# A change to a kernel

A Trainium2 kernel in raw Bass. Each change is traced through the code before it is run; then its result is given, and at the end why.

## The inputs

From the reference program:

~~~python
D_MODEL = 2048
BATCH = 1
SEQ = 256
DEPTH = 1
GLA_HEADS = 4
GLA_KW = D_MODEL // 2
GLA_VW = D_MODEL
GLA_DK = GLA_KW // GLA_HEADS
GLA_DV = GLA_VW // GLA_HEADS
GATE_RANK = 16
GATE_NORM = 16.0
CHUNK = 64
CONV_W = D_MODEL
CONV_K = 3
FFN_HIDDEN = 4 * D_MODEL
EPS = 1e-6
_WIDTHS = (GLA_KW, GLA_KW, GLA_VW, GLA_VW, GATE_RANK, CONV_W, CONV_W, CONV_W, D_MODEL, D_MODEL)
IN_COLS = GLA_KW * 2 + GLA_VW * 2 + GATE_RANK + CONV_W * 3 + D_MODEL * 2
HEAD_DIM = 64
MIX_WIDTH = D_MODEL
N_HEADS_A = (MIX_WIDTH // 2) // HEAD_DIM
N_HEADS_B = (MIX_WIDTH // 2) // HEAD_DIM
WIDTH_A = N_HEADS_A * HEAD_DIM
WIDTH_B = N_HEADS_B * HEAD_DIM
IN_WIDTH = 4 * WIDTH_A + 4 * WIDTH_B
DILATED_CONFIGS = ((128, 1), (512, 4), (2048, 16))
NUM_BUCKETS = 32
T5_MAX_DISTANCE = 1024
GRID_W = 64
NA_ROWS = 8
NA_COLS = 16
NA_COL_BLOCKS = GRID_W // NA_COLS
NA_KEY_COLS = 2 * NA_COLS
DEEPNORM_ALPHA = (2.0 * DEPTH) ** 0.25
DEEPNORM_BETA = (8.0 * DEPTH) ** -0.25
LN_EPS = 1e-5
def setup_inputs(seed=0):
    out = dict(first_inputs(seed))
    for name, value in second_inputs(seed + 1).items():
        if name != "x":
            out[name + "_2"] = value
    return out
def setup_inputs(seed=0):
    import zlib
    import numpy as np
    out = dict(_drawn_inputs(seed))
    spreads = {}
    factors = {'b_gate': 8.0,
     'g_gla_norm': 8.0,
     'g_ffn': 3.442,
     'g_final': 2.777,
     't5_bias_2': 8.0,
     'na_rpb_2': 5.137,
     'ln_bias_2': 2.84}
    for name, (base, spread) in spreads.items():
        noise = np.random.default_rng([zlib.crc32(name.encode()), seed]).standard_normal(out[name].shape)
        drawn = base * np.exp(spread * noise) if base else spread * noise
        out[name] = jnp.asarray(drawn.astype(out[name].dtype))
    for name, factor in factors.items():
        out[name] = (out[name] * factor).astype(out[name].dtype)
    return out
~~~

## The kernel

This version passes the check below. Parts that the changes do not touch are left out, as marked.

~~~python
import numpy as np
import concourse.bass as bass
from concourse import mybir
from contextlib import ExitStack
D = 2048
EPS = 1e-6
LN_EPS = 1e-5
ALPHA = 2.0 ** 0.25
G_MIX, B_GATE, G_GLA, CONV, G_FFN, G_FIN = 0, 16, 24, 28, 76, 92
UNITS = ([("q", j) for j in range(2)] + [("k", j) for j in range(2)] + [("v", j) for j in range(4)]
         + [("ga", j) for j in range(4)] + [("r", j) for j in range(4)] + [("ya", j) for j in range(4)]
         + [(n, j) for j in range(4) for n in ("cc", "cx", "cb")]
         + [("gb", j) for j in range(4)] + [("yb", j) for j in range(4)] + [("wo", j) for j in range(4)]
         + [(n, 4 * q + j) for q in range(4) for n in ("up", "down") for j in range(4)]
         + [(n, g) for g in range(4) for n in ("q2", "k2", "v2")]
         + [("y", g) for g in range(4)] + [("out", j) for j in range(4)])
UI = {key: u for u, key in enumerate(UNITS)}
NS = 4 * len(UNITS)
LATER = {"q": ("turn_qk",), "k": ("turn_qk",), "r": ("turn_r",), "cx": ("turn_cx", "conv0", "conv1"), "cb": ("mul_cb",),
         "yb": ("turn_yb",), "wo": ("turn_wo",), "up": ("turn_up",), "q2": ("none", "turn_qk2"),
         "k2": ("turn_qk2",), "y": ("none", "turn_y")}
LEVELS = (128, 64, 32, 16, 8, 4, 2, 1)
def spans(m):
    if m == 0:
        return [(2, 0, 128)]
    return [(0, 0, 0), (1, 128, 128)]
def jobs(s):
    out = []
    if s in (1, 2):
# ... lines 30 to 49 left out
        out.append(("logsig", 0))
    if s == 22:
        out.append(("scan", 0))
    if s == 23:
        out.append(("gram", -1))
    if 24 <= s < 40:
        m = (s - 24) // 2
        if s % 2 == 0:
            out.append(("land", m - 1))
            out.append(("level", m))
        else:
            out.append(("gram", m))
    if s == 40:
        out.append(("land", 7))
    if 39 <= s < 43:
        out.append(("split_v", s - 39))
    if s == 40:
        out.append(("split_sc", 0))
    if 41 <= s < 45:
        out.append(("mix", s - 41))
    if s == 45:
        out.append(("ro", 0))
    if s == 305:
        out.append(("fetch_gf", 0))
# ... lines 74 to 99 left out
        out.append(("post", s // 4))
    return out
def side_uses(job, a):
    if job in ("t5", "lr", "lr_turn", "lr_back"):
        return [(job,)]
    if job == "gate":
        return [(job, b) for b in range(4)]
    if job == "gram":
        return [(job, a, i) for i in range(len(spans(a)))]
    if job == "mix":
        return [(job, a, t) for t in range(2)]
    if job.startswith("turn") or job == "mul_cb":
        return [("turn", a, b) for b in range(2)]
    if job == "att":
        if a % 2:
            return [("values", (a - 3) // 2)] if a >= 3 else []
        return ([("probs", a - 2), ("probs", a - 1)] if a >= 2 else []) \
            + ([("scores", a), ("scores", a + 1)] if a < 32 else [])
    return []
def tmp_use(job, a):
    if job == "post" and UNITS[a][0] in ("q", "k", "r", "cc", "cb", "yb", "up", "q2", "k2", "y"):
        return [a]
    if job in ("turn_wo", "turn_x2"):
        return [a]
    return []
SN = {}
TN = {}
def number():
    order = [("vg",)] + [("x", g, b) for g in range(4) for b in range(2)] + [("vr",)]
    tmps = []
    for s in range(NS):
        for job, a in jobs(s):
            order += side_uses(job, a)
            tmps += tmp_use(job, a)
    for n, key in enumerate(order):
        SN[key] = n
    for n, u in enumerate(tmps):
        TN[u] = n
    return tmps
TMPS = number()
def two_block_program(nc, T, C, out):
    f32 = mybir.dt.float32
    f32r = mybir.dt.float32r
    u8 = mybir.dt.uint8
    ALU = mybir.AluOpType
    ACT = mybir.ActivationFunctionType
    AX = mybir.AxisListType
    ctx = ExitStack()
    with ctx:
        KB = 1024
# ... lines 150 to 156 left out
        def at(name, reg, off, shape, dt=f32):
            return nc.alloc_sbuf_tensor_at(name, shape, dt, offset=region[reg] + off)
        def small(name, shape, dt=f32, bytes_=4):
            n = bytes_
            for s in shape[1:]:
                n *= s
            t = nc.alloc_sbuf_tensor_at(name, shape, dt, offset=misc[0])
            misc[0] += (n + 31) // 32 * 32
            return t
# ... lines 166 to 170 left out
        tmp = [at(f"tmp{i}", "tmp", 4 * KB * i, [128, 2, 512]) for i in range(3)]
        X0 = at("X0", "X", 0, [128, 2, D])
        QK = at("QK", "X", 0, [128, 8, 256])
        SC = at("SC", "X", 8 * KB, [128, 3, 4, 128])
        X1 = at("X1", "X", 0, [128, 2, D])
        bia = [at(f"bia{i}", "X", 2 * KB * i, [128, 2, 256]) for i in range(2)]
        Sm = [at(f"Sm{i}", "X", 4 * KB + 2 * KB * i, [128, 2, 256]) for i in range(2)]
        PT = [at(f"PT{i}", "X", 8 * KB + 2 * KB * i, [128, 2, 256], f32r) for i in range(2)]
# ... lines 179 to 185 left out
        RB = at("RB", "X", 4 * KB, [16, 7, 128])
        t5t = at("t5t", "X", 8 * KB, [32, 16])
        VR = at("VR", "Y", 12 * KB + 64, [92, 128])
        VG = at("VG", "Y", 12 * KB + 576, [16, 128])
        GA = at("GA", "Y", 0, [128, 2, D])
        YT = at("YT", "Y", 0, [128, 16, 256])
        V = at("V", "V", 0, [128, 2, D])
        zp = at("zp", "V", 0, [128, 4, 258])
        uu = at("uu", "V", 5 * KB, [128, 4, 256])
        GB = at("GB", "V", 0, [128, 2, D])
# ... lines 196 to 199 left out
        qT = at("qT", "B", 0, [128, 8, 256])
        kT = at("kT", "B", 8 * KB, [128, 8, 256])
        cum = at("cum", "B", 16 * KB, [128, 8, 256])
        DD = at("DD", "B", 24 * KB, [128, 8, 256])
        xj = at("xj", "B", 24 * KB, [128, 2, 1024])
# ... lines 205 to 207 left out
        SCh = at("SCh", "X", 0, [128, 3, 4, 128], f32r)
        SCl = at("SCl", "W", 2 * KB, [128, 3, 4, 128], f32r)
# ... lines 210 to 221 left out
        lrn = at("lrn", "W", 5 * KB, [128, 2, 16])
        ident = small("ident", [128, 128])
        lvl = small("lvl", [128, 8, 128], u8, 1)
        VT = small("VT", [128, 108])
        rstd = [small(f"rstd{i}", [128, 2]) for i in range(3)]
        ssq = [small(f"ssq{i}", [128, 2, 4]) for i in range(3)]
        sst = [small(f"sst{i}", [128, 2]) for i in range(3)]
# ... lines 229 to 236 left out
        nmu = small("nmu", [128, 2])
        lvar = small("lvar", [128, 2])
        lrs = small("lrs", [128, 2])
        assert misc[0] <= 229368, misc[0]
        acc = [[ctx.enter_context(nc.psum_tensor(f"acc{i}{t}", [128, 512], f32)) for t in range(2)] for i in range(2)]
        side = [ctx.enter_context(nc.psum_tensor(f"side{i}", [128, 512], f32)) for i in range(4)]
        t5_d = nc.dram_tensor("t5_scratch", [16, 128, 512], f32).ap()
        rb_d = nc.dram_tensor("rb_scratch", [16, 7, 64, 128], f32).ap()
        xs_d = nc.dram_tensor("x_scratch", [256, D], f32).ap()
        def sem(name):
            return ctx.enter_context(nc.semaphore(name))
# ... lines 248 to 250 left out
        s_id, s_vg, s_vr, s_c = sem("s_id"), sem("s_vg"), sem("s_vr"), sem("s_c")
# ... lines 252 to 260 left out
        s_read = [sem(f"s_read{i}") for i in range(4)]
        s_th = sem("s_th")
        s_zero = sem("s_zero")
        s_lvl, s_one, s_z, s_scz, s_z0 = (sem(n) for n in ("s_lvl", "s_one", "s_z", "s_scz", "s_z0"))
        s_sq = [sem(f"s_sq{i}") for i in range(3)]
        s_ms, s_rt, s_rstd = sem("s_ms"), sem("s_rt"), sem("s_rstd")
        s_st, s_gh, s_gl, s_lh = sem("s_st"), sem("s_gh"), sem("s_gl"), sem("s_lh")
        s_vh1, s_vl1, s_sh, s_sl = sem("s_vh1"), sem("s_vl1"), sem("s_sh"), sem("s_sl")
        s_wh, s_wl, s_as, s_g1, s_cum = sem("s_wh"), sem("s_wl"), sem("s_as"), sem("s_g1"), sem("s_cum")
        s_xd, s_er, s_kq = sem("s_xd"), sem("s_er"), sem("s_kq")
        s_rv, s_rq, s_ro, s_rx = sem("s_rv"), sem("s_rq"), sem("s_ro"), sem("s_rx")
        s_cu, s_cm, s_ch, s_cv = sem("s_cu"), sem("s_cm"), sem("s_ch"), sem("s_cv")
        s_yb, s_pq, s_xf = sem("s_yb"), sem("s_pq"), sem("s_xf")
# ... lines 274 to 278 left out
        s_dv, s_ac, s_po = sem("s_dv"), sem("s_ac"), sem("s_po")
        def full(*key):
            n = SN[key]
            return s_full[n % 4], n // 4 + 1
        def seen(*key):
            n = SN[key]
            return s_read[n % 4], n // 4 + 1
        def mm_done(u):
            return s_mm, 4 * u + 4
        def evacuated(u):
            return s_ev[u % 2], 2 * (u // 2) + 2
        def split_done(s):
            return 7 + s if s > 0 else 4
        def arrived(s):
            return s_raw[s % 3], 16 * (s // 3 + (s % 3 > 1))
        def bias_in(h):
            return s_bia[h % 2], sum(32 if i < 16 else 64 for i in range(h % 2, h + 1, 2))
        def tmp_of(u):
            return tmp[TN[u] % 3]
        def tmp_free(u):
            n = TN[u] - 3
            if n < 0:
                return s_lvl, 1
            kind, j = UNITS[TMPS[n]]
            if kind == "wo":
                return s_sq[1], 2 * j + 2
            if kind == "down":
                return s_sq[2], 2 * (j - 12) + 2
            if kind == "cc":
                return full("turn", TMPS[n] + 1, 1)
            return full("turn", TMPS[n], 1)
        def hi_lo_of(u):
            kind, j = UNITS[u]
            if kind in ("ya", "yb", "up", "q2", "k2", "v2", "y"):
                return B_hi, B_lo
            return A_hi, A_lo
# ... lines 315 to 371 left out
        def asf(ap):
            return ap.bitcast(f32)
# ... lines 374 to 377 left out
        def two(ap):
            return ap.rearrange("p (a b) -> p a b", a=2)
        def sync(e):
            def load_x(g):
                e.dma_start(X0[:, :, 512 * g:512 * g + 512], x_v[:, :, 512 * g:512 * g + 512]).then_inc(s_xin[g], 16)
            def load_half(s, i):
                e.dma_start(raw[s][:, 2 * i:2 * i + 2, :], weights(s)[:, 2 * i:2 * i + 2, :]).then_inc(s_first[s][i], 16)
# ... lines 385 to 413 left out
        def pool(e):
# ... lines 415 to 417 left out
            for name in ("b_gate", "g_gla_norm", "conv_w", "g_ffn", "g_final"):
# ... lines 419 to 425 left out
                n = a.shape[0]
                e.dma_start(VR[row:row + n, :], a).then_inc(s_vr, 16)
                row += n
            e.dma_start(tmp[2][:, :, :], C["lvl"].rearrange("p (a m) t -> p a (m t)", a=2)).then_inc(s_c, 16)
            e.dma_start(wlr[:, :, :], w_in[:, 6144:6160].rearrange("(k p) n -> p k n", p=128)).then_inc(s_c, 16)
            e.dma_start(wgu[:, :], T["w_gate_up"][0]).then_inc(s_c, 16)
            e.wait_ge(s_c, 48)
            e.tensor_copy(lvl[:, :, :], tmp[2][:, :, :].rearrange("p a (m t) -> p (a m) t", t=128)).then_inc(s_lvl, 1)
            e.memset(ones[:, :], 1.0).then_inc(s_one, 1)
            e.memset(asf(wgs[:, :]), 0.0).then_inc(s_st, 1)
            e.memset(asf(lrs3[:, :]), 0.0).then_inc(s_st, 1)
            def fetch_bias(h):
                b = h % 2
# ... lines 439 to 531 left out
        def scalar(e):
# ... lines 533 to 538 left out
            def split(s):
                r = s % 3
                e.wait_ge(*arrived(s))
                if s >= 3:
                    e.wait_ge(s_mm, s - 2)
                e.activation(whi[r][:, :, :], raw[r][:, :, :], ACT.Copy).then_inc(s_hi, 1)
            def hi_of(key, dst, b):
                n = SN[key]
                e.wait_ge(*full(*key))
                e.activation(dst[:, 2 * b:2 * b + 2, :], two(side[n % 4][:, :]), ACT.Copy).then_inc(s_th, 1)
            def hi_scaled(key, dst, col, b):
                n = SN[key]
                e.wait_ge(*full(*key))
                for j in range(2):
                    g = VT[:, col + 2 * b + j:col + 2 * b + j + 1]
                    h = e.activation(dst[:, 2 * b + j, :], side[n % 4][:, 256 * j:256 * j + 256], ACT.Copy, scale=g)
                h.then_inc(s_th, 1)
            def split_part(s, k):
                e.wait_ge(s_first[s][k // 2], 16)
                e.activation(whi[s][:, k, :], raw[s][:, k, :], ACT.Copy).then_inc(s_hi, 1)
            def turn_x(g, parts=(0, 1)):
                for b in parts:
                    hi_scaled(("x", g, b), A_hi[:, 4 * g:4 * g + 4, :], G_MIX + 4 * g, b)
            def copies(u, dst, scale):
                for b in range(2):
                    n = SN["turn", u, b]
                    e.wait_ge(*full("turn", u, b))
                    e.activation(dst[:, 2 * b:2 * b + 2, :], two(side[n % 4][:, :]), ACT.Copy,
                                 scale=scale).then_inc(s_read[n % 4], 1)
            def squares(u, i, j):
                tm = tmp_of(u)
                e.wait_ge(*evacuated(u))
                e.wait_ge(*tmp_free(u))
                for t in range(2):
                    e.activation(tm[:, t, :], X1[:, t, 512 * j:512 * j + 512], ACT.Square,
                                 accum_out=ssq[i][:, t, j:j + 1]).then_inc(s_sq[i], 1)
            def root(n):
                e.wait_ge(s_ms, n + 1)
                e.activation(sst[n][:, :], sst[n][:, :], ACT.Sqrt).then_inc(s_rt, 1)
            def post(u):
                kind, j = UNITS[u]
                a0, a1 = acc[u % 2]
                ev = s_ev[u % 2]
                if u < len(UNITS) - 1:
                    e.wait_ge(*mm_done(u))
                if kind in ("q", "k", "cc", "cb", "q2", "k2"):
                    rs = rstd[2] if kind in ("q2", "k2") else rstd[0]
                    e.wait_ge(s_rstd, 3 if kind in ("q2", "k2") else 1)
                    e.wait_ge(*tmp_free(u))
                    e.activation(tmp_of(u)[:, 0, :], a0[:, :], ACT.Copy, scale=rs[:, 0:1]).then_inc(ev, 1)
                elif kind == "v":
                    e.wait_ge(s_rstd, 1)
                    e.activation(V[:, 0, 512 * j:512 * j + 512], a0[:, :], ACT.Copy, scale=rstd[0][:, 0:1]).then_inc(ev, 1)
                elif kind in ("ga", "gb"):
                    if kind == "gb":
                        e.wait_ge(s_cv, 8)
                    dst = GA if kind == "ga" else GB
                    for t in range(2):
                        e.activation(dst[:, t, 512 * j:512 * j + 512], acc[u % 2][t][:, :], ACT.Sigmoid,
                                     scale=rstd[0][:, t:t + 1]).then_inc(ev, 1)
                elif kind in ("r", "y"):
                    rs = rstd[0] if kind == "r" else rstd[2]
                    e.wait_ge(s_rstd, 1 if kind == "r" else 3)
                    e.wait_ge(*tmp_free(u))
                    for t in range(2):
                        e.activation(tmp_of(u)[:, t, :], acc[u % 2][t][:, :], ACT.Silu,
                                     scale=rs[:, t:t + 1]).then_inc(ev, 1)
                elif kind == "up":
                    e.wait_ge(s_rstd, 2)
                    e.wait_ge(*tmp_free(u))
                    e.activation(tmp_of(u)[:, 0, :], a0[:, :], ACT.Relu, scale=rstd[1][:, 0:1]).then_inc(ev, 1)
                elif kind == "v2":
                    if j >= 2:
                        e.wait_ge(*full("values", 4 * (j - 2) + 3))
                    e.wait_ge(s_rstd, 3)
                    for t in range(2):
                        e.activation(vhi[j][:, t, :], acc[u % 2][t][:, :], ACT.Copy,
                                     scale=rstd[2][:, t:t + 1]).then_inc(s_vh, 1)
                elif kind == "out" and j == 2:
                    e.activation(lrs[:, :], sst[2][:, :], ACT.Sqrt).then_inc(s_ac, 1)
# ... lines 619 to 626 left out
            for s in range(NS):
# ... lines 628 to 636 left out
                for job, a in jobs(s):
# ... lines 638 to 675 left out
                    elif job == "logsig":
# ... lines 677 to 680 left out
                        e.wait_ge(s_ac, ac)
                        e.activation(QK[:, :, :], QK[:, :, :], ACT.Exp, scale=-1.0).then_inc(s_ac, 1)
                        ac += 1
                        e.wait_ge(s_ac, ac)
                        e.activation(QK[:, :, :], QK[:, :, :], ACT.Ln, bias=1.0).then_inc(s_as, 1)
                    elif job == "level":
                        w = LEVELS[a]
                        dv = DD[:, :, :].rearrange("p j (n w) -> p (j n) w", w=2 * w)
                        e.wait_ge(s_xd, a + 1)
                        e.activation(dv[:, :, w:2 * w], dv[:, :, w:2 * w], ACT.Exp, scale=1.0 / 16).then_inc(s_er, 1)
                        e.activation(dv[:, :, 0:w], dv[:, :, 0:w], ACT.Exp, scale=-1.0 / 16).then_inc(s_er, 1)
                    elif job == "split_v":
                        c = slice(512 * a, 512 * a + 512)
                        e.wait_ge(s_kq, 16)
                        e.wait_ge(*evacuated(UI["v", a]))
                        e.activation(Vh[:, :, c], V[:, :, c], ACT.Copy).then_inc(s_vh1, 1)
                    elif job == "split_sc":
                        for i in range(2):
                            e.wait_ge(*seen("gram", 7, i))
                        e.activation(SCh[:, :, :, :], SC[:, :, :, :], ACT.Copy).then_inc(s_sh, 1)
                    elif job == "mix":
                        e.wait_ge(*full("mix", a, 1))
                        for t in range(2):
                            n = SN["mix", a, t]
# ... lines 705 to 709 left out
                            e.activation(V[:, t, 512 * a:512 * a + 512], side[n % 4][:, :],
                                         ACT.Copy).then_inc(s_read[n % 4], 1)
                    elif job == "ro":
                        e.wait_ge(s_rv, 1)
# ... lines 714 to 805 left out
        def vector(e):
# ... lines 807 to 810 left out
            def split(s):
                r = s % 3
                e.wait_ge(s_hi, split_done(s))
                e.tensor_tensor(wlo[r][:, :, :], raw[r][:, :, :], asf(whi[r][:, :, :]), ALU.subtract).then_inc(s_lo, 1)
            def lo_of(key, lo, hi, b):
                nonlocal th
                n = SN[key]
                th += 1
                e.wait_ge(s_th, th)
                e.tensor_tensor(lo[:, 2 * b:2 * b + 2, :], two(side[n % 4][:, :]), asf(hi[:, 2 * b:2 * b + 2, :]),
                                ALU.subtract).then_inc(s_read[n % 4], 1)
            def lo_scaled(key, lo, hi, col, b):
                nonlocal th
                n = SN[key]
                th += 1
                e.wait_ge(s_th, th)
                for j in range(2):
                    g = VT[:, col + 2 * b + j:col + 2 * b + j + 1]
                    d = e.scalar_tensor_tensor(out=lo[:, 2 * b + j, :], in0=side[n % 4][:, 256 * j:256 * j + 256], scalar=g,
                                               in1=asf(hi[:, 2 * b + j, :]), op0=ALU.mult, op1=ALU.subtract)
                d.then_inc(s_read[n % 4], 1)
            def split_part(s, k):
                e.wait_ge(s_hi, 4 * s + k + 1)
                e.tensor_tensor(wlo[s][:, k, :], raw[s][:, k, :], asf(whi[s][:, k, :]), ALU.subtract).then_inc(s_lo, 1)
            def turn_x(g, parts=(0, 1)):
                for b in parts:
                    lo_scaled(("x", g, b), A_lo[:, 4 * g:4 * g + 4, :], A_hi[:, 4 * g:4 * g + 4, :], G_MIX + 4 * g, b)
            def rms(n):
                nonlocal dv
                count = (2, 4, 4)[n]
                e.wait_ge(s_sq[n], 2 * count)
                e.tensor_reduce(sst[n][:, :], ssq[n][:, :, 0:count], AX.X, ALU.add).then_inc(s_dv, 1)
                dv += 1
                e.wait_ge(s_dv, dv)
                e.tensor_scalar(sst[n][:, :], sst[n][:, :], 1.0 / D, EPS, ALU.mult, ALU.add).then_inc(s_ms, 1)
                e.wait_ge(s_rt, n + 1)
                e.reciprocal(rstd[n][:, :], sst[n][:, :]).then_inc(s_rstd, 1)
            def land(m):
                for i, (o, ss, t0) in enumerate(spans(m)):
                    n = SN["gram", m, i]
                    ps = side[n % 4][:, :].rearrange("p (h t) -> p h t", h=4)
                    e.wait_ge(*full("gram", m, i))
                    e.wait_ge(s_scz, 1)
                    if m == 0:
                        e.tensor_copy(SC[:, o, :, :], ps).then_inc(s_read[n % 4], 1)
                    else:
                        mk = lvl[:, 7 if m < 0 else m - 1, :].unsqueeze(1).to_broadcast([128, 4, 128])
                        e.wait_ge(s_lvl, 1)
                        e.copy_predicated(SC[:, o, :, :], mk, ps).then_inc(s_read[n % 4], 1)
            def level(m):
                w = LEVELS[m]
                dd = DD[:, :, :].rearrange("p j (n w) -> p (j n) w", w=2 * w)
                qv = QK[:, :, :].rearrange("p j (n w) -> p (j n) w", w=2 * w)
                qt = qT[:, :, :].rearrange("p j (n w) -> p (j n) w", w=2 * w)
                kt = kT[:, :, :].rearrange("p j (n w) -> p (j n) w", w=2 * w)
                if m > 0:
                    e.wait_ge(*full("gram", m - 1, len(spans(m - 1)) - 1))
                else:
                    for b in range(2):
                        e.wait_ge(*seen("turn", UI["k", 1], b))
                e.wait_ge(s_er, 2 * m + 1)
                e.tensor_tensor(qv[:, :, w:2 * w], qt[:, :, w:2 * w], dd[:, :, w:2 * w], ALU.mult).then_inc(s_kq, 1)
                e.wait_ge(s_er, 2 * m + 2)
                e.tensor_tensor(qv[:, :, 0:w], kt[:, :, 0:w], dd[:, :, 0:w], ALU.mult).then_inc(s_kq, 1)
            def post(u):
                nonlocal dv
# ... lines 877 to 882 left out
                if kind in ("q", "k", "cc", "cb", "q2", "k2"):
                    rs = rstd[2] if kind in ("q2", "k2") else rstd[0]
                    e.wait_ge(s_rstd, 3 if kind in ("q2", "k2") else 1)
                    e.wait_ge(*tmp_free(u))
                    e.tensor_scalar(tmp_of(u)[:, 1, :], a1[:, :], rs[:, 1:2], None, ALU.mult).then_inc(ev, 1)
                elif kind == "v":
                    e.tensor_scalar(V[:, 1, cols], a1[:, :], rstd[0][:, 1:2], None, ALU.mult).then_inc(ev, 1)
# ... lines 890 to 948 left out
            def divide(h):
                nonlocal dv
                b = h % 2
                e.wait_ge(s_ex, 2 * h + 2)
                e.reciprocal(rd[b][:, :], den[b][:, :]).then_inc(s_dv, 1)
                dv += 1
                e.wait_ge(s_dv, dv)
                for t in range(2):
                    d = e.tensor_scalar(Sm[b][:, t, :], Sm[b][:, t, :], rd[b][:, t:t + 1], None, ALU.mult)
                d.then_inc(s_pn, 1)
            def finish(t):
                v, r, m = lvar[:, t:t + 1], lrs[:, t:t + 1], nmu[:, t:t + 1]
                e.wait_ge(s_dv, dv)
                e.tensor_scalar(v, mv[:, t, 1:2], LN_EPS, None, ALU.add).then_inc(s_var, 1)
                e.wait_ge(s_sd, t + 1)
                e.reciprocal(r, v).then_inc(s_rs, 1)
                e.wait_ge(s_rs, t + 1)
                e.scalar_tensor_tensor(out=m, in0=mv[:, t, 0:1], scalar=-1.0, in1=r, op0=ALU.mult,
                                       op1=ALU.mult).then_inc(s_nmu, 1)
                e.wait_ge(s_lb, 6)
                for i, c in enumerate(vcols):
                    last_stage(X2[:, t, c], gain_at[i], bias_at[i], t, r)
            def last_stage(xv, gn, bi, t, r):
                nonlocal dv
                e.scalar_tensor_tensor(out=xv, in0=xv, scalar=mv[:, t, 0:1], in1=gn, op0=ALU.subtract,
                                       op1=ALU.mult).then_inc(s_dv, 1)
                dv += 1
                e.wait_ge(s_dv, dv)
                e.scalar_tensor_tensor(out=xv, in0=xv, scalar=r, in1=bi, op0=ALU.mult, op1=ALU.add).then_inc(s_od, 1)
# ... lines 978 to 985 left out
            for s in range(NS):
# ... lines 987 to 996 left out
                for job, a in jobs(s):
# ... lines 998 to 1009 left out
                    elif job == "gate":
                        for b in range(4):
                            n = SN["gate", b]
                            e.wait_ge(*full("gate", b))
                            for j in range(2):
                                k = 2 * b + j
                                z = e.tensor_scalar(DD[:, k, :], side[n % 4][:, 256 * j:256 * j + 256],
                                                    VT[:, B_GATE + k:B_GATE + k + 1], None, ALU.add)
                            z.then_inc(s_read[n % 4], 1)
                    elif job == "logsig":
                        e.wait_ge(s_as, 1)
                        e.scalar_tensor_tensor(out=QK[:, :, :], in0=DD[:, :, :], scalar=0.0, in1=QK[:, :, :], op0=ALU.min,
                                               op1=ALU.subtract).then_inc(s_g1, 1)
                    elif job == "scan":
                        e.wait_ge(s_g1, 1)
                        e.wait_ge(s_one, 1)
                        for k in range(8):
                            c = e.tensor_tensor_scan(cum[:, k, :], ones[:, :], QK[:, k, :], 0.0, ALU.mult, ALU.add)
                        c.then_inc(s_cum, 1)
                    elif job == "land":
                        land(a)
                    elif job == "level":
                        level(a)
                    elif job == "split_v":
                        c = slice(512 * a, 512 * a + 512)
                        e.wait_ge(s_xd, 8)
                        e.wait_ge(s_vh1, a + 1)
                        e.tensor_tensor(Vl[:, :, c], V[:, :, c], asf(Vh[:, :, c]), ALU.subtract).then_inc(s_vl1, 1)
                    elif job == "split_sc":
                        e.wait_ge(s_sh, 1)
                        e.tensor_tensor(SCl[:, :, :, :], SC[:, :, :, :], asf(SCh[:, :, :, :]), ALU.subtract).then_inc(s_sl, 1)
                    elif job == "ro":
                        e.wait_ge(*seen("mix", 3, 1))
                        e.tensor_scalar(ro[:, :, :], sso[:, :, :], 1.0 / 512, EPS, ALU.mult, ALU.add).then_inc(s_rv, 1)
                        e.wait_ge(s_rq, 1)
                        e.reciprocal(ro[:, :, :], ro[:, :, :]).then_inc(s_ro, 1)
# ... lines 1046 to 1143 left out
        def tensor(e):
            def take(key):
                n = SN[key]
                if n >= 4:
                    e.wait_ge(s_read[n % 4], n // 4)
                return side[n % 4], s_full[n % 4]
            def vectors(key, src, n):
                bank, done = take(key)
                e.transpose(bank[:, 0:n], src[:, :], ident[0:n, 0:n]).then_inc(done, 1)
# ... lines 1153 to 1173 left out
            def turn(key, b, src):
                bank, done = take(key)
                for j in range(2):
                    for t in range(2):
                        f = e.transpose(bank[:, 256 * j + 128 * t:256 * j + 128 * t + 128], src(t, 2 * b + j), ident[:, :])
                f.then_inc(done, 1)
            def zeros(n):
                for i in range(n):
                    e.matmul(acc[1][0][:, 0:256], tmp[0][:, 0, 0:128], tmp[0][:, 0, 0:256], start=True, stop=True)
            def turn_x(g):
                for b in range(2):
                    if g > 0 or b > 0:
                        e.wait_ge(s_xin[g], 16)
                    else:
                        e.wait_ge(s_xa, 16)
                    turn(("x", g, b), b, lambda t, j: X0[:, t, 512 * g + 128 * j:512 * g + 128 * j + 128])
            def gram(m):
                if m < 0:
                    for n in range(2):
                        for j in range(2):
                            for b in range(2):
                                e.wait_ge(*seen("turn", UI["qk"[n], j], b))
                    lh, rh = kT, qT
                else:
                    e.wait_ge(s_kq, 2 * m + 2)
                    lh = rh = QK
                for i, (o, ss, t0) in enumerate(spans(m)):
                    bank, done = take(("gram", m, i))
                    for h in range(4):
                        for dd in range(2):
                            j = 2 * h + dd
                            f = e.matmul(bank[:, 128 * h:128 * h + 128], lh[:, j, ss:ss + 128], rh[:, j, t0:t0 + 128],
                                         start=dd == 0, stop=dd == 1)
                    f.then_inc(done, 1)
            def mix(h):
                vh = slice(512 * h, 512 * h + 512)
                if h == 0:
                    e.wait_ge(s_sl, 1)
                e.wait_ge(s_vl1, h + 1)
                for t, pairs in ((0, ((0, 0),)), (1, ((2, 0), (1, 1)))):
                    bank, done = take(("mix", h, t))
                    last = len(pairs) - 1
                    for i, (o, s) in enumerate(pairs):
                        e.matmul(bank[:, :], SCl[:, o, h, :], Vh[:, s, vh], start=i == 0, stop=False)
                        e.matmul(bank[:, :], SCh[:, o, h, :], Vl[:, s, vh], start=False, stop=False)
                        f = e.matmul(bank[:, :], SCh[:, o, h, :], Vh[:, s, vh], start=False, stop=i == last)
                    f.then_inc(done, 1)
            def scores(h):
                g, j = h // 8, (h % 8) // 2
                if h % 8 == 0:
                    for name in ("q2", "k2"):
                        for b in range(2):
                            e.wait_ge(*seen("turn", UI[name, g], b))
                bank0, done0 = take(("scores", h))
                bank1, done1 = take(("scores", h + 1))
# ... lines 1229 to 1239 left out
            def probs(h):
                b = h % 2
                e.wait_ge(s_pn, h + 1)
                bank, done = take(("probs", h))
                for s in range(2):
                    for t in range(2):
                        f = e.transpose(bank[:, 256 * s + 128 * t:256 * s + 128 * t + 128],
                                        Sm[b][:, t, 128 * s:128 * s + 128], ident[:, :])
                f.then_inc(done, 1)
# ... lines 1249 to 1269 left out
            for s in range(NS):
# ... lines 1271 to 1290 left out
                for job, a in jobs(s):
# ... lines 1292 to 1310 left out
                    elif job == "lr_back":
                        e.wait_ge(*seen("lr_turn"))
                        bank, done = take(("lr_back",))
                        for t in range(2):
                            f = e.transpose(bank[0:16, 128 * t:128 * t + 128], lrn[:, t, :], ident[:, :])
                        f.then_inc(done, 1)
                    elif job == "gate":
                        e.wait_ge(*seen("lr_back"))
                        e.wait_ge(s_gl, 1)
                        for b in range(4):
                            bank, done = take(("gate", b))
                            for j in range(2):
                                k = 2 * b + j
                                f = e.matmul(bank[:, 256 * j:256 * j + 256], wgs[:, 128 * k:128 * k + 128], lrs3[:, :],
                                             start=True, stop=True)
                            f.then_inc(done, 1)
                    elif job == "gram":
                        gram(a)
                    elif job == "mix":
                        mix(a)
                    elif job.startswith("turn") or job == "mul_cb":
                        kind, j = UNITS[a]
# ... lines 1333 to 1338 left out
                        else:
                            e.wait_ge(*evacuated(a))
                        if kind in ("wo", "down"):
                            src = X1[:, :, 512 * (j % 4):512 * (j % 4) + 512]
# ... lines 1343 to 1362 left out
def shape_constants():
    c = {"ident": np.eye(128, dtype=np.float32)}
    s, t = np.meshgrid(np.arange(128), np.arange(128), indexing="ij")
    lv = np.zeros((128, 8, 128), np.float32)
    for m, w in enumerate((64, 32, 16, 8, 4, 2, 1)):
        lv[:, m, :] = (s // (2 * w) == t // (2 * w)) & (s % (2 * w) < w) & (t % (2 * w) >= w)
    lv[:, 7, :] = s == t
    c["lvl"] = lv
    rel = np.arange(512) - 255
    half, exact = 16, 8
# ... lines 1373 to 1384 left out
    seen = (sk % 64 >= first) & (sk % 64 < first + 16)
    c["mskb"] = np.where(seen, 0.0, -1e30).astype(np.float32)
    return c
_INS = ["x", "g_mix", "w_in", "w_gate_up", "b_gate", "g_gla_norm", "w_gla_out", "conv_w", "w_conv_out", "w_o", "g_ffn",
        "w_ffn_up", "w_ffn_down", "g_final", "w_in_2", "w_out_2", "t5_bias_2", "na_rpb_2", "ln_gain_2", "ln_bias_2"]
def kernel(**inputs):
# ... lines 1391 to 1396 left out
    for name in _INS:
        a = _np.ascontiguousarray(inputs[name])
        arrays[f"in_{name}"] = a
        T[name] = nc.dram_tensor(f"in_{name}", a.shape, _mybir.dt.from_np(a.dtype), kind="ExternalInput").ap()
    for name, a in shape_constants().items():
        arrays[f"const_{name}"] = a
        C[name] = nc.dram_tensor(f"const_{name}", a.shape, _mybir.dt.from_np(a.dtype), kind="ExternalInput").ap()
    out = nc.dram_tensor("out", (1, 256, 2048), _mybir.dt.float32, kind="ExternalOutput").ap()
# ... lines 1405 to 1408 left out
~~~

## The check

Each version is built for the chip and then run in the instruction-level simulator with its race detector on. The run must end, and the outputs must be finite and agree with the reference within bounds. A version can fail by a data race, a semaphore race, a deadlock, NaN or inf, wrong values, a read of memory that it has not written, or a refusal by the build. The simulator fills memory that was never written with NaN and refuses most reads of bytes that still belong to an earlier tile.

## Change 1, to the kernel above

~~~diff
--- before.py
+++ after.py
@@ -20,10 +20,6 @@
          "yb": ("turn_yb",), "wo": ("turn_wo",), "up": ("turn_up",), "q2": ("none", "turn_qk2"),
          "k2": ("turn_qk2",), "y": ("none", "turn_y")}
 LEVELS = (128, 64, 32, 16, 8, 4, 2, 1)
-def spans(m):
-    if m == 0:
-        return [(2, 0, 128)]
-    return [(0, 0, 0), (1, 128, 128)]
 def jobs(s):
     out = []
     if s in (1, 2):
@@ -50,12 +46,15 @@
         out.append(("logsig", 0))
     if s == 22:
         out.append(("scan", 0))
+    if s in (12, 16):
+        out.append(("diag", s // 4 - 3))
     if s == 23:
-        out.append(("gram", -1))
+        out.append(("diag_land", 0))
     if 24 <= s < 40:
         m = (s - 24) // 2
         if s % 2 == 0:
-            out.append(("land", m - 1))
+            if m > 0:
+                out.append(("land", m - 1))
             out.append(("level", m))
         else:
             out.append(("gram", m))
@@ -63,11 +62,11 @@
         out.append(("land", 7))
     if 39 <= s < 43:
         out.append(("split_v", s - 39))
-    if s == 40:
+    if s == 41:
         out.append(("split_sc", 0))
-    if 41 <= s < 45:
-        out.append(("mix", s - 41))
-    if s == 45:
+    if 42 <= s < 46:
+        out.append(("mix", s - 42))
+    if s == 46:
         out.append(("ro", 0))
     if s == 305:
         out.append(("fetch_gf", 0))
@@ -100,12 +99,14 @@
         out.append(("post", s // 4))
     return out
 def side_uses(job, a):
+    if job == "split_sc":
+        return [("turn_sc",)]
     if job in ("t5", "lr", "lr_turn", "lr_back"):
         return [(job,)]
     if job == "gate":
         return [(job, b) for b in range(4)]
     if job == "gram":
-        return [(job, a, i) for i in range(len(spans(a)))]
+        return [(job, a)]
     if job == "mix":
         return [(job, a, t) for t in range(2)]
     if job.startswith("turn") or job == "mul_cb":
@@ -171,7 +172,7 @@
         tmp = [at(f"tmp{i}", "tmp", 4 * KB * i, [128, 2, 512]) for i in range(3)]
         X0 = at("X0", "X", 0, [128, 2, D])
         QK = at("QK", "X", 0, [128, 8, 256])
-        SC = at("SC", "X", 8 * KB, [128, 3, 4, 128])
+        SC = at("SC", "X", 8 * KB, [128, 4, 4, 128])
         X1 = at("X1", "X", 0, [128, 2, D])
         bia = [at(f"bia{i}", "X", 2 * KB * i, [128, 2, 256]) for i in range(2)]
         Sm = [at(f"Sm{i}", "X", 4 * KB + 2 * KB * i, [128, 2, 256]) for i in range(2)]
@@ -222,6 +223,7 @@
         lrn = at("lrn", "W", 5 * KB, [128, 2, 16])
         ident = small("ident", [128, 128])
         lvl = small("lvl", [128, 8, 128], u8, 1)
+        dmask = small("dmask", [128, 128], u8, 1)
         VT = small("VT", [128, 108])
         rstd = [small(f"rstd{i}", [128, 2]) for i in range(3)]
         ssq = [small(f"ssq{i}", [128, 2, 4]) for i in range(3)]
@@ -237,6 +239,7 @@
         nmu = small("nmu", [128, 2])
         lvar = small("lvar", [128, 2])
         lrs = small("lrs", [128, 2])
+        dg = small("dg", [128, 2, 4])
         assert misc[0] <= 229368, misc[0]
         acc = [[ctx.enter_context(nc.psum_tensor(f"acc{i}{t}", [128, 512], f32)) for t in range(2)] for i in range(2)]
         side = [ctx.enter_context(nc.psum_tensor(f"side{i}", [128, 512], f32)) for i in range(4)]
@@ -265,9 +268,9 @@
         s_sq = [sem(f"s_sq{i}") for i in range(3)]
         s_ms, s_rt, s_rstd = sem("s_ms"), sem("s_rt"), sem("s_rstd")
         s_st, s_gh, s_gl, s_lh = sem("s_st"), sem("s_gh"), sem("s_gl"), sem("s_lh")
-        s_vh1, s_vl1, s_sh, s_sl = sem("s_vh1"), sem("s_vl1"), sem("s_sh"), sem("s_sl")
+        s_vh1, s_vl1, s_sh, s_sl, s_sc = sem("s_vh1"), sem("s_vl1"), sem("s_sh"), sem("s_sl"), sem("s_sc")
         s_wh, s_wl, s_as, s_g1, s_cum = sem("s_wh"), sem("s_wl"), sem("s_as"), sem("s_g1"), sem("s_cum")
-        s_xd, s_er, s_kq = sem("s_xd"), sem("s_er"), sem("s_kq")
+        s_xd, s_er, s_kq, s_dg = sem("s_xd"), sem("s_er"), sem("s_kq"), sem("s_dg")
         s_rv, s_rq, s_ro, s_rx = sem("s_rv"), sem("s_rq"), sem("s_ro"), sem("s_rx")
         s_cu, s_cm, s_ch, s_cv = sem("s_cu"), sem("s_cm"), sem("s_ch"), sem("s_cv")
         s_yb, s_pq, s_xf = sem("s_yb"), sem("s_pq"), sem("s_xf")
@@ -431,6 +434,8 @@
             e.dma_start(wgu[:, :], T["w_gate_up"][0]).then_inc(s_c, 16)
             e.wait_ge(s_c, 48)
             e.tensor_copy(lvl[:, :, :], tmp[2][:, :, :].rearrange("p a (m t) -> p (a m) t", t=128)).then_inc(s_lvl, 1)
+            e.wait_ge(s_id, 16)
+            e.tensor_copy(dmask[:, :], ident[:, :]).then_inc(s_lvl, 1)
             e.memset(ones[:, :], 1.0).then_inc(s_one, 1)
             e.memset(asf(wgs[:, :]), 0.0).then_inc(s_st, 1)
             e.memset(asf(lrs3[:, :]), 0.0).then_inc(s_st, 1)
@@ -585,6 +590,8 @@
                     rs = rstd[2] if kind in ("q2", "k2") else rstd[0]
                     e.wait_ge(s_rstd, 3 if kind in ("q2", "k2") else 1)
                     e.wait_ge(*tmp_free(u))
+                    if u == UI["k", 1]:
+                        e.wait_ge(s_dg, 1)
                     e.activation(tmp_of(u)[:, 0, :], a0[:, :], ACT.Copy, scale=rs[:, 0:1]).then_inc(ev, 1)
                 elif kind == "v":
                     e.wait_ge(s_rstd, 1)
@@ -600,6 +607,8 @@
                     rs = rstd[0] if kind == "r" else rstd[2]
                     e.wait_ge(s_rstd, 1 if kind == "r" else 3)
                     e.wait_ge(*tmp_free(u))
+                    if u == UI["r", 0]:
+                        e.wait_ge(s_dg, 2)
                     for t in range(2):
                         e.activation(tmp_of(u)[:, t, :], acc[u % 2][t][:, :], ACT.Silu,
                                      scale=rs[:, t:t + 1]).then_inc(ev, 1)
@@ -695,9 +704,9 @@
                         e.wait_ge(*evacuated(UI["v", a]))
                         e.activation(Vh[:, :, c], V[:, :, c], ACT.Copy).then_inc(s_vh1, 1)
                     elif job == "split_sc":
-                        for i in range(2):
-                            e.wait_ge(*seen("gram", 7, i))
-                        e.activation(SCh[:, :, :, :], SC[:, :, :, :], ACT.Copy).then_inc(s_sh, 1)
+                        for i, o in enumerate((2, 0, 1)):
+                            e.wait_ge(s_sc, i + 1)
+                            e.activation(SCh[:, o, :, :], SC[:, o, :, :], ACT.Copy).then_inc(s_sh, 1)
                     elif job == "mix":
                         e.wait_ge(*full("mix", a, 1))
                         for t in range(2):
@@ -845,18 +854,25 @@
                 e.tensor_scalar(sst[n][:, :], sst[n][:, :], 1.0 / D, EPS, ALU.mult, ALU.add).then_inc(s_ms, 1)
                 e.wait_ge(s_rt, n + 1)
                 e.reciprocal(rstd[n][:, :], sst[n][:, :]).then_inc(s_rstd, 1)
+            def diag(j):
+                nonlocal dv
+                e.wait_ge(*evacuated(UI["q", j]))
+                e.wait_ge(*evacuated(UI["k", j]))
+                e.scalar_tensor_tensor(out=xj[:, :, 0:512], in0=tmp_of(UI["q", j])[:, :, :], scalar=0.0625,
+                                       in1=tmp_of(UI["k", j])[:, :, :], op0=ALU.mult, op1=ALU.mult).then_inc(s_dv, 1)
+                dv += 1
+                e.wait_ge(s_dv, dv)
+                e.tensor_reduce(dg[:, :, 2 * j:2 * j + 2], xj[:, :, 0:512].rearrange("p t (h d) -> p t h d", h=2),
+                                AX.X, ALU.add).then_inc(s_dg, 1)
             def land(m):
-                for i, (o, ss, t0) in enumerate(spans(m)):
-                    n = SN["gram", m, i]
-                    ps = side[n % 4][:, :].rearrange("p (h t) -> p h t", h=4)
-                    e.wait_ge(*full("gram", m, i))
-                    e.wait_ge(s_scz, 1)
-                    if m == 0:
-                        e.tensor_copy(SC[:, o, :, :], ps).then_inc(s_read[n % 4], 1)
-                    else:
-                        mk = lvl[:, 7 if m < 0 else m - 1, :].unsqueeze(1).to_broadcast([128, 4, 128])
-                        e.wait_ge(s_lvl, 1)
-                        e.copy_predicated(SC[:, o, :, :], mk, ps).then_inc(s_read[n % 4], 1)
+                n = SN["gram", m]
+                ps = side[n % 4][:, :].rearrange("p (h t) -> p h t", h=4)
+                e.wait_ge(*full("gram", m))
+                if m == 0:
+                    e.tensor_copy(SC[:, 2, :, :], ps).then_inc(s_read[n % 4], 1)
+                else:
+                    mk = lvl[:, m - 1, :].unsqueeze(1).to_broadcast([128, 4, 128])
+                    e.copy_predicated(SC[:, 3, :, :], mk, ps).then_inc(s_read[n % 4], 1)
             def level(m):
                 w = LEVELS[m]
                 dd = DD[:, :, :].rearrange("p j (n w) -> p (j n) w", w=2 * w)
@@ -864,12 +880,20 @@
                 qt = qT[:, :, :].rearrange("p j (n w) -> p (j n) w", w=2 * w)
                 kt = kT[:, :, :].rearrange("p j (n w) -> p (j n) w", w=2 * w)
                 if m > 0:
-                    e.wait_ge(*full("gram", m - 1, len(spans(m - 1)) - 1))
+                    e.wait_ge(*full("gram", m - 1))
                 else:
                     for b in range(2):
                         e.wait_ge(*seen("turn", UI["k", 1], b))
                 e.wait_ge(s_er, 2 * m + 1)
-                e.tensor_tensor(qv[:, :, w:2 * w], qt[:, :, w:2 * w], dd[:, :, w:2 * w], ALU.mult).then_inc(s_kq, 1)
+                if m == 0:
+                    e.tensor_tensor(qv[:, :, w:2 * w], qt[:, :, w:2 * w], dd[:, :, w:2 * w], ALU.mult).then_inc(s_kq, 1)
+                else:
+                    q4, t4, d4 = (x[:, :, :].rearrange("p j (n w) -> p j n w", w=2 * w) for x in (QK, qT, DD))
+                    half = 64 // w
+                    for b in range(2):
+                        to, fr = slice(half * (1 - b), half * (2 - b)), slice(half * b, half * (b + 1))
+                        c = e.tensor_tensor(q4[:, :, to, w:2 * w], t4[:, :, fr, w:2 * w], d4[:, :, fr, w:2 * w], ALU.mult)
+                    c.then_inc(s_kq, 1)
                 e.wait_ge(s_er, 2 * m + 2)
                 e.tensor_tensor(qv[:, :, 0:w], kt[:, :, 0:w], dd[:, :, 0:w], ALU.mult).then_inc(s_kq, 1)
             def post(u):
@@ -1026,6 +1050,17 @@
                         for k in range(8):
                             c = e.tensor_tensor_scan(cum[:, k, :], ones[:, :], QK[:, k, :], 0.0, ALU.mult, ALU.add)
                         c.then_inc(s_cum, 1)
+                    elif job == "diag":
+                        diag(a)
+                    elif job == "diag_land":
+                        e.wait_ge(s_scz, 1)
+                        e.wait_ge(s_lvl, 2)
+                        e.wait_ge(s_dg, 2)
+                        for o in range(2):
+                            e.copy_predicated(SC[:, o, :, :], dmask[:, :].unsqueeze(1).to_broadcast([128, 4, 128]),
+                                              dg[:, o, :].unsqueeze(2).to_broadcast([128, 4, 128])).then_inc(s_dv, 1)
+                            dv += 1
+                        e.wait_ge(s_dv, dv)
                     elif job == "land":
                         land(a)
                     elif job == "level":
@@ -1036,8 +1071,16 @@
                         e.wait_ge(s_vh1, a + 1)
                         e.tensor_tensor(Vl[:, :, c], V[:, :, c], asf(Vh[:, :, c]), ALU.subtract).then_inc(s_vl1, 1)
                     elif job == "split_sc":
-                        e.wait_ge(s_sh, 1)
-                        e.tensor_tensor(SCl[:, :, :, :], SC[:, :, :, :], asf(SCh[:, :, :, :]), ALU.subtract).then_inc(s_sl, 1)
+                        upper = lvl[:, 7, :].unsqueeze(1).to_broadcast([128, 4, 128])
+                        n = SN["turn_sc",]
+                        e.wait_ge(s_kq, 16)
+                        c = e.copy_predicated(SC[:, 0, :, :], upper, SC[:, 3, :, :]).then_inc(s_sc, 1)
+                        e.wait_ge(*full("turn_sc"))
+                        ps = side[n % 4][:, :].rearrange("p (h t) -> p h t", h=4)
+                        e.copy_predicated(SC[:, 1, :, :], upper, ps).then_inc(s_sc, 1)
+                        for i, o in enumerate((2, 0, 1)):
+                            e.wait_ge(s_sh, i + 1)
+                            e.tensor_tensor(SCl[:, o, :, :], SC[:, o, :, :], asf(SCh[:, o, :, :]), ALU.subtract).then_inc(s_sl, 1)
                     elif job == "ro":
                         e.wait_ge(*seen("mix", 3, 1))
                         e.tensor_scalar(ro[:, :, :], sso[:, :, :], 1.0 / 512, EPS, ALU.mult, ALU.add).then_inc(s_rv, 1)
@@ -1188,27 +1231,24 @@
                         e.wait_ge(s_xa, 16)
                     turn(("x", g, b), b, lambda t, j: X0[:, t, 512 * g + 128 * j:512 * g + 128 * j + 128])
             def gram(m):
-                if m < 0:
-                    for n in range(2):
-                        for j in range(2):
-                            for b in range(2):
-                                e.wait_ge(*seen("turn", UI["qk"[n], j], b))
-                    lh, rh = kT, qT
-                else:
-                    e.wait_ge(s_kq, 2 * m + 2)
-                    lh = rh = QK
-                for i, (o, ss, t0) in enumerate(spans(m)):
-                    bank, done = take(("gram", m, i))
-                    for h in range(4):
-                        for dd in range(2):
-                            j = 2 * h + dd
-                            f = e.matmul(bank[:, 128 * h:128 * h + 128], lh[:, j, ss:ss + 128], rh[:, j, t0:t0 + 128],
-                                         start=dd == 0, stop=dd == 1)
-                    f.then_inc(done, 1)
+                w = LEVELS[m]
+                e.wait_ge(s_kq, 2 * m + 2)
+                bank, done = take(("gram", m))
+                for h in range(4):
+                    for dd in range(2):
+                        row = QK[:, 2 * h + dd, :]
+                        f = e.matmul(bank[:, 128 * h:128 * h + 128], row[:, 0:128], row[:, 128:256], start=dd == 0, stop=dd == 1)
+                f.then_inc(done, 1)
+            def turn_sc():
+                e.wait_ge(*seen("gram", 7))
+                bank, done = take(("turn_sc",))
+                for h in range(4):
+                    f = e.transpose(bank[:, 128 * h:128 * h + 128], SC[:, 1, h, :], ident[:, :])
+                f.then_inc(done, 1)
             def mix(h):
                 vh = slice(512 * h, 512 * h + 512)
                 if h == 0:
-                    e.wait_ge(s_sl, 1)
+                    e.wait_ge(s_sl, 3)
                 e.wait_ge(s_vl1, h + 1)
                 for t, pairs in ((0, ((0, 0),)), (1, ((2, 0), (1, 1)))):
                     bank, done = take(("mix", h, t))
@@ -1326,6 +1366,8 @@
                             f.then_inc(done, 1)
                     elif job == "gram":
                         gram(a)
+                    elif job == "split_sc":
+                        turn_sc()
                     elif job == "mix":
                         mix(a)
                     elif job.startswith("turn") or job == "mul_cb":
@@ -1365,7 +1407,8 @@
     s, t = np.meshgrid(np.arange(128), np.arange(128), indexing="ij")
     lv = np.zeros((128, 8, 128), np.float32)
     for m, w in enumerate((64, 32, 16, 8, 4, 2, 1)):
-        lv[:, m, :] = (s // (2 * w) == t // (2 * w)) & (s % (2 * w) < w) & (t % (2 * w) >= w)
+        lv[:, m, :] = (s // (2 * w) == t // (2 * w)) & (s // w != t // w)
+    lv[:, 7, :] = s < t
     lv[:, 7, :] = s == t
     c["lvl"] = lv
     rel = np.arange(512) - 255
~~~

### Trace

1. The hunks, in order.
- `spans` goes. Jobs `diag` (s = 12, 16) and `diag_land` (s = 23) arrive; `land` runs only for m > 0; `split_sc` moves to 41, `mix` to 42..45, `ro` to 46.
- `side_uses`: `split_sc` takes one bank use `("turn_sc",)`, and `gram` takes one use per level.
- `SC` grows from 3 to 4 slots (X + 8 KB, 6 to 8 KB). New are `dmask` (128 B), `dg` (32 B), `s_sc` and `s_dg`.
- pool: writes `dmask` from `ident`, second increment of `s_lvl`.
- scalar: `post` waits on `s_dg` for k1 and r0; `split_sc` becomes three waits and three copies.
- vector: `diag`, `diag_land`, new `land`, `level` with swapped q blocks, new `split_sc`.
- tensor: one-bank `gram`, new `turn_sc`, `mix` waits `s_sl` 3.
- constants: level masks become symmetric; `lv[:, 7]` is assigned `s < t`, then `s == t`.

2. Does `SC` still fit in X? `X0` is [128, 2, 2048] fp32, or 16 KB. `SC` now covers 8..16 KB, inside the extent X already has. `SCh` covers X 0..6 KB and does not overlap it. The `small` growth is 160 B; the total cannot be formed because the other small tensors are partly left out.

3. Does `diag` read tmp slots that are still intact? Tmp numbers are q0=0, q1=1, k0=2, k1=3, r0=4, so slots 0, 1, 2, 0, 1. diag(0) needs slots 0 and 2. The first overwriter of slot 0 is k1: its scalar half waits `s_dg` 1, and its vector half comes after diag(0) on the same queue, where diag(0) has waited `s_dv` between its product and reduction. diag(1) needs slots 1 and 0. r0 overwrites slot 1, and its scalar `post` waits `s_dg` 2. r1 takes slot 2, last read by diag(0); r2 takes slot 0, and scalar reaches it only after the `s_dg` 2 wait. Closed by those two waits.

4. Are the `diag_land` operands written? `dmask` is written by pool behind `s_id` 16, and the reader waits `s_lvl` 2. `dg` is complete at `s_dg` 2. `SC` slots 0 and 1 are behind `s_scz` 1, whose memset is left out. The two predicated copies increment `s_dv` and are waited for. The earlier `s_lvl` 1 waits still mean the lvl copy is done, since the dmask copy follows it on pool and writes nothing in tmp.

5. What do the new level and gram compute? For m = 1, w = 64 and half = 1. At b = 0, q of block 0 goes to block 1's upper half; at b = 1 the reverse. k stays in place. The gram at (s, t) with s low and t high is k0[s]·q0[t]; with s high and t low it is q1[s]·k1[t]. The last level, m = 7, has w = 1 and half = 64 and swaps the same way. Slot 3 therefore holds block 0 scores above the diagonal and the transpose of block 1 scores below. Level 0 keeps the unswapped form, and `land(0)` fills slot 2. Each `gram(m)` waits `s_kq` 2m+2, from 2 to 16, which matches two increments per level.

6. Is the bank order consistent? `number()` walks jobs in the order tensor does, and `turn_sc` is numbered at s = 41, before mix at 42. `turn_sc()` waits `seen("gram", 7)`, which `land(7)` at s = 40 supplies. `full("turn_sc")` builds the key `("turn_sc",)`, which exists. No fault there.

7. Are the three waits of scalar's `split_sc` met? Scalar runs
`for i, o in enumerate((2, 0, 1)): e.wait_ge(s_sc, i + 1)`.
The waits are 1 (slot 2), 2 (slot 0) and 3 (slot 1). `s_sc` is introduced by this diff, so every user of it is shown. The increments are `c = e.copy_predicated(SC[:, 0, ...]).then_inc(s_sc, 1)` and `e.copy_predicated(SC[:, 1, ...]).then_inc(s_sc, 1)`. `land`, `turn_sc` and pool give none. Vector reaches 1 after its first copy. Tensor's transpose needs only `seen("gram", 7)` and the earlier use of its bank, so vector then reaches 2. Nothing brings 3.

8. Consequence of step 7. Scalar copies slots 2 and 0, giving `s_sh` = 2, and stops at `s_sc` >= 3. Vector subtracts for slots 2 and 0, giving `s_sl` = 2, and stops at `s_sh` 3. Tensor stops at `s_sl` 3 in `mix(0)`. None of the missing increments can come from anywhere else. The run hangs.

9. Is the `turn_sc` bank released? The second predicated copy reads `ps` and increments only `s_sc`. No instruction increments `s_read[n % 4]` for this n, though `n` was computed. The use n + 4 in `take` waits for `s_read[n % 4]` >= (n + 4) // 4, which is one more than what is delivered. The missing increment is a second, independent hang on the same bank.

10. Are the values right apart from that? `turn_sc` transposes `SC[:, 1, h, :]`, which at that point holds only its initial content and the diagonal, while block 1's scores lie in slot 3. Also `lv[:, 7, :] = s == t` overwrites `s < t`, so `upper` selects the diagonal alone. Slot 0 would lose its diagonal and never receive the scores above it. Both would give wrong values, but the output depends on `mix`, which never starts.

11. Could an unwritten read come first? Slot 3's diagonal is never written by `land`, as levels 1..7 cover only s != t. The extent of the memset is left out; those bytes lie under `X0`, whose load wrote them, so the never-written fill is not there, but the simulator refuses most reads of bytes that still belong to an earlier tile, so that the memset covers slot 3 is assumed. No unordered access shows before the stop: `SCh` overlays `QK`, and scalar writes it only after `s_sc` 1, which vector gives after `land(7)` waited for gram 7.

12. Ranking. The missing third `s_sc` increment is certain on every schedule and stops three engines before mix. The missing `s_read` increment would hang just after it. The wrong mask and wrong transpose source would surface only in a run that ended. The forecast is a hang.

Verdict before the run: it deadlocks (chance of passing: 1 in 100).

### Result

The version failed with a data race.

~~~text
RaceCondition: Single-core race (core 0)
READ(SC_67) without proper synchronization with prior op WRITE(SC_67) which is DVE instruction #135, but this READ is only synchronized with DVE instructions through #131.
Prior Instruction I-3850 : DVE CopyPredicated wait:S[s_full0]>=9 out=[dt.float32@SC_67_set+1536:[[2048, 128], [1, 512]]] in=[dt.uint8@lvl_137_set+768:[[1024, 128], [0, 4], [1, 128]], dt.float32@side0_set:[[512, 128], [1, 512]]]  update:S[s_read0]++1
Current Instruction I-3860 : DVE CopyPredicated wait:S[s_kq]>=16 out=[dt.float32@SC_67_set:[[2048, 128], [1, 512]]] in=[dt.uint8@lvl_137_set+896:[[1024, 128], [0, 4], [1, 128]], dt.float32@SC_67_set+1536:[[2048, 128], [1, 512]]]  update:S[s_sc]++1
~~~

## Trying a fix

The prior op, DVE #135, is `land(7)` writing slot 3 of `SC_67` (+1536) and raising s_read0. The current op, the first `copy_predicated` of vector's `split_sc`, reads that slot but waits only for `s_kq` 16. Level 7 raised that count before gram 7, so it covers DVE only through #131, and queue order does not publish the later write. The added `e.wait_ge(s_kq, 16)` is at fault; `seen("gram", 7)` is the increment attached to the write. The same block has slips that steps 7, 9 and 10 found: no third `s_sc`, no release of the turned bank, a transpose of slot 1 and an overwritten mask. One `s_read` increment can both free the bank and tell scalar that slot 1 is ready.

~~~diff
--- before.py
+++ after.py
@@ -705,6 +705,9 @@
                         e.activation(Vh[:, :, c], V[:, :, c], ACT.Copy).then_inc(s_vh1, 1)
                     elif job == "split_sc":
-                        for i, o in enumerate((2, 0, 1)):
-                            e.wait_ge(s_sc, i + 1)
+                        for o in (2, 0, 1):
+                            if o == 1:
+                                e.wait_ge(*seen("turn_sc"))
+                            else:
+                                e.wait_ge(s_sc, 1)
                             e.activation(SCh[:, o, :, :], SC[:, o, :, :], ACT.Copy).then_inc(s_sh, 1)
                     elif job == "mix":
@@ -1074,9 +1077,9 @@
                         upper = lvl[:, 7, :].unsqueeze(1).to_broadcast([128, 4, 128])
                         n = SN["turn_sc",]
-                        e.wait_ge(s_kq, 16)
-                        c = e.copy_predicated(SC[:, 0, :, :], upper, SC[:, 3, :, :]).then_inc(s_sc, 1)
+                        e.wait_ge(*seen("gram", 7))
+                        e.copy_predicated(SC[:, 0, :, :], upper, SC[:, 3, :, :]).then_inc(s_sc, 1)
                         e.wait_ge(*full("turn_sc"))
                         ps = side[n % 4][:, :].rearrange("p (h t) -> p h t", h=4)
-                        e.copy_predicated(SC[:, 1, :, :], upper, ps).then_inc(s_sc, 1)
+                        e.copy_predicated(SC[:, 1, :, :], upper, ps).then_inc(s_read[n % 4], 1)
                         for i, o in enumerate((2, 0, 1)):
                             e.wait_ge(s_sh, i + 1)
@@ -1244,5 +1247,5 @@
                 bank, done = take(("turn_sc",))
                 for h in range(4):
-                    f = e.transpose(bank[:, 128 * h:128 * h + 128], SC[:, 1, h, :], ident[:, :])
+                    f = e.transpose(bank[:, 128 * h:128 * h + 128], SC[:, 3, h, :], ident[:, :])
                 f.then_inc(done, 1)
             def mix(h):
@@ -1410,5 +1413,4 @@
         lv[:, m, :] = (s // (2 * w) == t // (2 * w)) & (s // w != t // w)
     lv[:, 7, :] = s < t
-    lv[:, 7, :] = s == t
     c["lvl"] = lv
     rel = np.arange(512) - 255
~~~

The new wait covers the last write of slot 3, and vector, tensor and scalar then form a chain without a cycle: three `s_sh`, three `s_sl`, one `s_read` for the turned bank. Slots 0 and 1 keep their diagonals and take the scores above them. The risks lie in left-out lines: what the memset behind `s_scz` covers, and whether any later writer of X or W relies on the old single `s_sl` or `s_sh`. A pass is likely. Chance of passing: 83 in 100.

The patched version passed the check.

The run confirms the wait and, together, the repairs of the counts, the transpose and the mask; no hunk was tested alone. The patched version was not run on a chip. It cures the fault and keeps the change: one gram bank per level, one combined slot and one transpose. No needed order is missing from the printed lines, and no other place there asks for mending. The risks named in left-out lines did not show.

## Why change 1 failed

The rule comes from the message: a DVE read of what DVE wrote needs an explicit drain between the two, or a wait on a count that the writer, or a later compute op of that engine, raises, or on one that another engine raises after such a wait; queue order is not enough. Before the change, scalar's `split_sc` waited for `seen("gram", 7, i)`, and vector read `SC` only after `s_sh`, which carried that order back to it.

The Trainium skill's Vector page says that a same-engine read-after-write can be stale on trn2, and that one intervening DVE op removes it in the measured cases. Here `split_v` 1 and 2 come between the two, so on that evidence this pair probably reads correctly on a chip (not run). The failing version would still hang there, because the third `s_sc` increment is missing.

The trace in hindsight. Step 11 is wrong: "No unordered access shows before the stop". It checked `SCh` over `QK`, but never asked what orders vector's own read of `SC[:, 3, :, :]` after `land(7)`. Step 7 likewise let vector pass its first copy without testing `e.wait_ge(s_kq, 16)`. The printed increments show the gap: `s_kq` belongs to `level`, while `land` increments `s_read`. Step 8's "The run hangs" and the forecast of step 12 missed the result for that reason: this copy precedes every stuck wait, so the run ended at the race.

The other faults hold by the code, though no run shows one alone. The third `s_sc` increment (steps 7 and 8) and the `s_read` increment (step 9) are missing. The transpose of slot 1 and the `s == t` overwrite (step 10) would give wrong values. The patched version has none of them: scalar waits for `s_sc` 1 and `seen("turn_sc")`, the second copy increments `s_read`, the transpose reads slot 3, and the overwrite is gone.

To carry over. When a raw Bass change adds a Vector instruction that reads what an earlier Vector instruction wrote, find the semaphore the writer itself increments and check that the reader waits for that count, for one that a later compute instruction of that engine raises, or for one that another engine raises after such a wait, or that an explicit drain stands between the two. A wait on an older instruction of the same engine does not cover it.
